# A change to a kernel

A Trainium2 kernel in raw Bass. Each change is traced through the code before it is run; then its result is given, and at the end why.

## The inputs

From the reference program:

~~~python
D_MODEL = 1024
BATCH = 1
SEQ = 1024
DEPTH = 1
RET_HEADS = 4
RET_DK = 128
RET_DV = 256
RET_CHUNK = 128
NSA_HEADS = 8
NSA_KV_GROUPS = 2
NSA_GROUP_HEADS = NSA_HEADS // NSA_KV_GROUPS
NSA_DK = 64
CMP_BLOCK = 32
CMP_STRIDE = 16
CMP_HIDDEN = 256
SEL_BLOCK = 64
SEL_TOPK = 8
WINDOW = 512
D_FF = 2816
CONV_W = 3
EPS = 1e-6
NEG = -1e30
FORCE = 1e9
IN_SIZES = (RET_HEADS * RET_DK, RET_HEADS * RET_DK, RET_HEADS * RET_DV, RET_HEADS * RET_DV,
            NSA_HEADS * NSA_DK,
            NSA_KV_GROUPS * NSA_DK, NSA_KV_GROUPS * NSA_DK, NSA_KV_GROUPS * NSA_DK,
            NSA_KV_GROUPS * NSA_DK, NSA_KV_GROUPS * NSA_DK, NSA_KV_GROUPS * NSA_DK,
            3 * NSA_HEADS, D_MODEL, D_MODEL)
N_IN = sum(IN_SIZES)
_first_inputs = first_inputs
_narrow_inputs = first_inputs
D_MIX = D_MODEL
D_RWKV = D_MIX // 2
D_S5 = D_MIX - D_RWKV
RWKV_HEAD = 64
N_RWKV_HEADS = D_RWKV // RWKV_HEAD
LORA_W = 64
LORA_A = 64
LORA_G = 128
S5_CH = 16
S5_STATE = 64
def setup_inputs(seed=0):
    out = dict(first_inputs(seed))
    for name, value in second_inputs(seed + 1).items():
        if name != "x":
            out[name + "_2"] = value
    return out
def setup_inputs(seed=0):
    import zlib
    import numpy as np
    out = dict(_drawn_inputs(seed))
    spreads = {}
    factors = {'cmp_b1_v': 3.581,
     'b_ada_2': 8.0,
     'rw_w2_2': 8.0,
     'rw_a0_2': 8.0,
     'rw_a2_2': 4.957,
     'rw_k_k_2': 23.07,
     'rw_k_a_2': 7.902,
     'rw_lnx_w_2': 32.166,
     'rw_lnx_b_2': 200.0,
     's5_a_re_2': 64.0,
     's5_a_im_2': 64.0,
     's5_log_dt_2': 64.0,
     's5_b_re_2': 64.0,
     's5_b_im_2': 64.0,
     's5_c_re_2': 64.0,
     's5_c_im_2': 64.0,
     's5_b_glu_2': 28.746,
     's5_gain_2': 24.631}
    for name, (base, spread) in spreads.items():
        noise = np.random.default_rng([zlib.crc32(name.encode()), seed]).standard_normal(out[name].shape)
        drawn = base * np.exp(spread * noise) if base else spread * noise
        out[name] = __import__('jax').numpy.asarray(drawn.astype(out[name].dtype))
    for name, factor in factors.items():
        out[name] = (out[name] * factor).astype(out[name].dtype)
    return out
~~~

## The kernel

This version passes the check below. Parts that the changes do not touch are left out, as marked.

~~~python
from contextlib import ExitStack, contextmanager
import numpy as np
import concourse.bass as bass
from concourse import mybir
P = 128
F32 = mybir.dt.float32
F32R = mybir.dt.float32r
ACT = mybir.ActivationFunctionType
ALU = mybir.AluOpType
AX = mybir.AxisListType.X
S = 1024
D = 1024
KD = D // P
NT = S // P
HALF = 512
NH = S // HALF
# ... lines 17 to 23 left out
RET_H, RET_DK, RET_DV = 4, 128, 256
NSA_H, NSA_G, NSA_D = 8, 2, 64
# ... lines 26 to 28 left out
N_KROWS = N_BLK + 2
WINDOW = 512
# ... lines 31 to 35 left out
GP = S5_G // 2
STEP = 8
NCK = S // STEP
KB = 1024
ARENA = 17 * KB
NORM_AT = 176
# ... lines 42 to 44 left out
    def at(self, name, kib, shape, dtype=F32):
        return self.nc.alloc_sbuf_tensor_at(name, shape, dtype, offset=ARENA + int(kib * KB))
@contextmanager
def phase(nc, names, banks=()):
    with ExitStack() as ctx:
        sems = {n: nc.alloc_semaphore(name=f"{n}_{nc.next_id()}") for n in names.split()}
        psum = {n: ctx.enter_context(nc.psum_tensor(f"{n}_{nc.next_id()}", shape, dt)) for n, shape, dt in banks}
# ... lines 52 to 58 left out
    def do(self, ins):
        self.n += 1
        ins.then_inc(self.sem, 1)
        return ins
# ... lines 63 to 78 left out
def pairs(eng, n, body, between=None):
    def both_parities(p):
        for b in range(2):
            body(p, b)
# ... lines 83 to 89 stand in the diff
    names += "acc_read0 acc_read1 vector_step scalar_step stored0 stored1 loaded0 loaded1 epilogue_a0 epilogue_a1 epilogue_b0 epilogue_b1 " + extra
    names += RMS_SEMS if norm else ""
# ... lines 92 to 100 stand in the diff
        if norm:
# ... lines 102 to 108 stand in the diff
                tiles, view = (KD, then) if u == n_units else (k_tiles, weight(u))
                sp.dma_start(raw[b][:, 0:tiles, :], view).then_inc(s[f"weight_loaded{b}"], 16)
        @block.gpsimd
        def _(pool):
# ... lines 113 to 119 stand in the diff
                pool.wait_ge(s[f"hi_done{b}"], nth(u))
                nc.gpsimd.tensor_tensor(w_lo[b][:, 0:tiles, :], raw[b][:, 0:tiles, :], w_hi[b][:, 0:tiles, :],
                                        ALU.subtract).then_inc(s[f"split_done{b}"], 1)
                if norm and u == norm.pool_unit:
                    norm.pool_part(pool)
        @block.tensor
        def _(pe):
            for u in range(n_units):
                b = u % 2
                if u >= ready_units:
# ... lines 130 to 135 stand in the diff
def pool_high(nc, out, x, one):
    return nc.gpsimd.tensor_tensor(out, x, one.unsqueeze(2).broadcast_to(x.shape), ALU.mult)
def three_pass(nc, acc, w_hi, w_lo, hi, lo, k_tiles, w_cols=slice(0, P), ready=None):
    last = None
# ... lines 140 to 142 left out
        last = tile_products(nc, acc, w_hi, w_lo, hi, lo, k, k_tiles, w_cols)
    return last
def tile_products(nc, acc, w_hi, w_lo, hi, lo, k, k_tiles, w_cols=slice(0, P), halves=NH):
    for i, (w, x) in enumerate(((w_hi, hi), (w_hi, lo), (w_lo, hi))):
        for t in range(halves):
            last = nc.tensor.matmul(acc[:, t, :], w[:, k, w_cols], x[:, k, t * HALF:(t + 1) * HALF],
                                    start=(k == 0 and i == 0), stop=(k == k_tiles - 1 and i == 2))
    return last
# ... lines 151 to 154 left out
PRM = {}
# ... lines 156 to 159 left out
    PRM[_name] = _row
    _row += _n
ADA = 256
PRM_ROWS = 2
PRM_COLS = ADA + 48 + 80
# ... lines 165 to 172 left out
        self.nc, self.env, self.ins = nc, env, ins
# ... lines 174 to 192 left out
        nc, env, stats = self.nc, self.env, self.stats
# ... lines 194 to 219 left out
        nc, env, stats = self.nc, self.env, self.stats
# ... lines 221 to 246 left out
            nc.vector.tensor_tensor(env["lo"][:, :, c], self.mid[i % 2][:], env["hi"][:, :, c], ALU.subtract).then_inc(s["lo_done"], 1)
# ... lines 248 to 262 left out
        nc.vector.tensor_copy(env["prm"][:, 0:PRM_ROWS * P], rows_ps.rearrange("p r c -> p (r c)")).then_inc(s["prm_done"], 1)
# ... lines 264 to 292 left out
def rms_programs(nc, mem, env, block, s, tot, name, at, tails, act_middle=None, ready_sums=None):
    xT, ones, ident = env["xT"], env["ones"], env["ident"]
    sq = [mem.at(f"{name}_sq{b}", at + 4 * b, [P, S]) for b in range(2)]
    sums = ready_sums or mem.at(f"{name}_sums", at + 8, [P, S])
# ... lines 297 to 302 left out
    def _(act):
        for k in range(0 if ready_sums else KD):
            b = k % 2
            if k >= 2:
                act.wait_ge(s["summed"], k - 1)
            nc.scalar.activation(sq[b][:], xT[:, k, :], ACT.Square).then_inc(s[f"squared{b}"], 1)
        act.wait_ge(s["norm_step"], 2)
        nc.scalar.activation(compact[:], compact[:], ACT.Sqrt).then_inc(s["root_done"], 1)
        act.wait_ge(s["root_turned"], 1)
        nc.scalar.activation(row[:], tot[0:NT, 1, 0:P], ACT.Copy).then_inc(s["row_done"], 1)
        if act_middle:
            act_middle(act)
        if act_tail:
            act_tail(act)
    @block.vector
    def _(dve):
        for k in range(0 if ready_sums else KD):
            dve.wait_ge(s[f"squared{k % 2}"], k // 2 + 1)
            if k == 0:
                nc.vector.tensor_copy(sums[:], sq[0][:]).then_inc(s["summed"], 1)
            else:
                dve.wait_ge(s["summed"], k)
                nc.vector.tensor_tensor(sums[:], sums[:], sq[k % 2][:], ALU.add).then_inc(s["summed"], 1)
        dve.wait_ge(s["total"], 1)
        steps = Steps(dve, s["norm_step"])
        steps.link(nc.vector.tensor_scalar(compact[:], tot[:, 0, 0:NT], 1.0 / D, EPS, ALU.mult, ALU.add))
        steps.do(nc.vector.reciprocal(compact[:], compact[:]))
        dve.wait_ge(s["rstd_done"], 1)
        dve_tail(dve)
# ... lines 332 to 349 left out
    def __init__(self, nc, mem, env, name, gain=None, scale=None, shift=None, sums=None):
        self.nc, self.mem, self.env, self.name, self.gain, self.scale, self.shift = nc, mem, env, name, gain, scale, shift
        self.sums = sums
    def programs(self, block, s, tot, at, act_middle=None):
        nc, prm, xT, gain, scale, shift = self.nc, self.env["prm"], self.env["xT"], self.gain, self.scale, self.shift
        hi = self.env["hi"]
# ... lines 356 to 380 left out
        nc, hi, lo = self.nc, self.env["hi"], self.env["lo"]
# ... lines 382 to 385 left out
        nc, hi, lo = self.nc, self.env["hi"], self.env["lo"]
        for k in range(1, KD):
            pool.wait_ge(self.s["hi_done"], k + 1)
            nc.gpsimd.tensor_tensor(lo[:, k, :], self.mid[k % 2][:], hi[:, k, :], ALU.subtract).then_inc(self.s["lo_done"], 1)
# ... lines 390 to 396 left out
        nc, prm, xT, hi = self.nc, self.env["prm"], self.env["xT"], self.env["hi"]
        ones, ident = self.env["ones"], self.env["ident"]
        gain, scale, shift, name = self.gain, self.scale, self.shift, self.name
# ... lines 400 to 403 left out
        first, second = compact[:, 0:NT], compact[:, NT:2 * NT]
# ... lines 405 to 421 left out
        def _(act):
            act.wait_ge(s["norm_step"], 7)
            nc.scalar.activation(compact[:], compact[:], ACT.Sqrt).then_inc(s["root_done"], 1)
            act.wait_ge(s["root_turned"], 1)
            nc.scalar.activation(row[:], tot[0:2 * NT, 1, 0:P], ACT.Copy).then_inc(s["row_done"], 1)
            act.wait_ge(s["ada_ready"], 2)
            for k in range(KD):
                act.wait_ge(s["mid_done"], k + 1)
                nc.scalar.activation(mid[k % 2][:], mid[k % 2][:], ACT.Identity, bias=prm[:, shift + k:shift + k + 1],
                                     scale=prm[:, scale + k:scale + k + 1]).then_inc(s["modulated"], 1)
                act.wait_ge(s["modulated"], k + 1)
                nc.scalar.activation(hi[:, k, :], mid[k % 2][:], ACT.Copy).then_inc(s["hi_done"], 1)
# ... lines 434 to 460 left out
def norm_out(nc, mem, env, name, gain, out, sums):
    xT, prm, ident, ones = env["xT"], env["prm"], env["ident"], env["ones"]
# ... lines 463 to 466 left out
    TURNS = 3
    banks = [("tot", [P, HALF], F32)] + [(f"turn{b}", [P, KD, P], F32) for b in range(TURNS)]
    with phase(nc, "gains_ready total norm_step root_done stored turned0 turned1 turned2 read0 read1 read2 ", banks) as (block, s, ps):
        tot = ps["tot"]
        @block.tensor
        def _(pe):
            for i in range(NT):
                last = nc.tensor.matmul(tot[:, i:i + 1], sums[:, i * P:(i + 1) * P], ones[:, 0:1], start=True, stop=True)
            last.then_inc(s["total"], 1)
            pe.wait_ge(s["gains_ready"], KD)
            for i in range(NT):
                b = i % TURNS
                if i >= TURNS:
                    pe.wait_ge(s[f"read{b}"], i // TURNS)
                for k in range(KD):
                    last = nc.tensor.matmul(ps[f"turn{b}"][:, k, :], xT[:, k, i * P:(i + 1) * P], diag[k][:], start=True, stop=True)
                last.then_inc(s[f"turned{b}"], 1)
        @block.vector
        def _(dve):
            for k in range(KD):
                nc.vector.tensor_scalar(diag[k][:], ident[:], prm[:, gain + k:gain + k + 1], None, ALU.mult).then_inc(s["gains_ready"], 1)
            steps = Steps(dve, s["norm_step"])
            dve.wait_ge(s["total"], 1)
            steps.link(nc.vector.tensor_scalar(compact[:], tot[:, 0:NT], 1.0 / D, EPS, ALU.mult, ALU.add))
            steps.do(nc.vector.reciprocal(compact[:], compact[:]))
            dve.wait_ge(s["root_done"], 1)
            for i in range(1, NT, 2):
                b = i % TURNS
                dve.wait_ge(s[f"turned{b}"], i // TURNS + 1)
                nc.vector.tensor_scalar(rows[i][:].rearrange("p (k f) -> p k f", k=KD), ps[f"turn{b}"][:], compact[:, i:i + 1], None,
                                        ALU.mult).then_inc(s[f"read{b}"], 1)
        @block.scalar
        def _(act):
            act.wait_ge(s["norm_step"], 2)
            nc.scalar.activation(compact[:], compact[:], ACT.Sqrt).then_inc(s["root_done"], 1)
            act.wait_ge(s["root_done"], 1)
            for i in range(0, NT, 2):
                b = i % TURNS
                act.wait_ge(s[f"turned{b}"], i // TURNS + 1)
                nc.scalar.activation(rows[i][:].rearrange("p (k f) -> p k f", k=KD), ps[f"turn{b}"][:], ACT.Copy,
                                     scale=compact[:, i:i + 1]).then_inc(s[f"read{b}"], 1)
        @block.sync
        def _(sp):
            for i in range(NT):
# ... lines 511 to 517 stand in the diff
        @block.scalar
        def _(act):
            for u in range(KD):
                act.wait_ge(s[f"acc_read{u % 2}"], u // 2 + 1)
                if u > 0:
                    act.wait_ge(s["sum_done"], u)
                nc.scalar.activation(sq[:], xT[:, u, :], ACT.Square).then_inc(s["square_done"], 1)
        @block.vector
        def _(dve):
# ... lines 527 to 537 left out
            def add_square(u):
                dve.wait_ge(s["square_done"], u + 1)
                if u == 0:
                    nc.vector.tensor_copy(sums[:], sq[:]).then_inc(s["sum_done"], 1)
                else:
                    dve.wait_ge(s["sum_done"], u)
                    nc.vector.tensor_tensor(sums[:], sums[:], sq[:], ALU.add).then_inc(s["sum_done"], 1)
            for u in range(KD):
# ... lines 546 to 552 stand in the diff
ADA_W = 2 * P
def feed_forward(nc, mem, env, name, up, down, kind, norm, sums, gate=None, w_ada=None):
    xT, prm, hi, lo = env["xT"], env["prm"], env["hi"], env["lo"]
    C = FT // 2
    at = 104
    raw = [mem.at(f"{name}_raw{b}", at + 4 * b, [P, KD, P]) for b in range(2)]
    w_hi = [mem.at(f"{name}_whi{b}", at + 8 + 4 * b, [P, KD, P], F32R) for b in range(2)]
    w_lo = [mem.at(f"{name}_wlo{b}", at + 16 + 4 * b, [P, KD, P], F32R) for b in range(2)]
# ... lines 561 to 578 left out
    banks = [(n, [P, NH, HALF], F32) for n in ("up0", "up1", "dn0", "dn1")]
    with phase(nc, names, banks) as (block, s, ps):
        acc = [ps["up0"], ps["up1"]]
# ... lines 582 to 646 left out
        def _(pool):
            def split_up(c, j):
                for i in range(2):
                    pool.wait_ge(s[f"up_done{i}"], 2 * c + j)
                    pool.wait_ge(s[f"up_hi{i}"], 2 * c + j + 1)
                    nc.gpsimd.tensor_tensor(w_lo[i][:], raw[i][:], w_hi[i][:], ALU.subtract).then_inc(s[f"up_split{i}"], 1)
            def split_down(d):
                pool.wait_ge(s["chunk_done"], d)
                pool.wait_ge(s["down_hi"], d + 1)
                nc.gpsimd.tensor_tensor(d_lo[:], d_raw[:], d_hi[:], ALU.subtract).then_inc(s["down_split"], 1)
            turns(pool, split_up, split_down, norm.pool_part)
# ... lines 658 to 871 left out
def projections_and_retention(nc, mem, env, w_in, projT, Y, s5d, N_, selT, ocmp, then, ins):
    prm, ident, hi, lo = env["prm"], env["ident"], env["hi"], env["lo"]
    N = len(PROJ_UNITS)
# ... lines 875 to 879 left out
    at = 104
    raw, w_hi, w_lo = mem.weights
# ... lines 882 to 892 left out
    col = mem.at("ret_col", 205, [P, 2 * RET_H])
# ... lines 894 to 934 left out
    before = mem.at("cmp_before", 196, [P, N_BLK, N_BLK])
# ... lines 936 to 953 left out
    banks = [("acc0", [P, NH, HALF], F32), ("acc1", [P, NH, HALF], F32), ("tot", [P, NH, HALF], F32), ("turn", [P, HALF], F32), ("s5", [P, HALF], F32)]
    with phase(nc, names, banks) as (block, s, ps):
        acc = [ps["acc0"], ps["acc1"]]
# ... lines 957 to 1820 left out
        self.nc, self.x, self.hi, self.lo = nc, x, hi, lo
    def programs(self, block, s, tot, at):
        nc, x, hi, lo = self.nc, self.x, self.hi, self.lo
        self.s = s
        @block.scalar
        def _(act):
            for k in range(KD):
                nc.scalar.activation(hi[:, k, :], x(k), ACT.Copy).then_inc(s["hi_done"], 1)
        @block.vector
        def _(dve):
            for k in range(KD):
                dve.wait_ge(s["hi_done"], k + 1)
                nc.vector.tensor_tensor(lo[:, k, :], x(k), hi[:, k, :], ALU.subtract).then_inc(s["lo_done"], 1)
# ... lines 1834 to 1842 left out
    low, blk = slice(0, NSA_D), slice(NSA_D, NSA_D + N_KROWS)
# ... lines 1844 to 1848 left out
    SEMS = "keys_in keys_high keys_rest edges_in query_in query_step query_split "
# ... lines 1850 to 1852 left out
        self.N, self.projT, self.selT, self.ins = N, projT, selT, ins
        self.one = mem.one
        self.raw = [mem.at(f"nsa_kraw{j}", 168 + 8 * j, [P, NSA_G, S]) for j in range(2)]
    def programs(self, block, s, tot, at):
        super().programs(block, s, tot, at)
        nc, N, raw, projT, ins = self.nc, self.N, self.raw, self.projT, self.ins
        rows = NSA_D + N_KROWS
        low = slice(0, NSA_D)
        @block.gpsimd
        def _(pool):
            for j, t in enumerate((KS, KW)):
                k = projT[t * P:(t + 1) * P, :].rearrange("(g d) t -> d g t", d=NSA_D)
                pool.dma_start(raw[j][low], k).then_inc(s["keys_in"], 16)
                pool.dma_start(raw[j][NSA_D:rows], ins[("k_krows", "k_wrows")[j]]).then_inc(s["keys_in"], 16)
            load_queries(nc, pool, N["qh"][0], projT, self.selT, ins, 0, s["query_in"])
            pool.dma_start(N["edges"][:], ins["k_edges"]).then_inc(s["edges_in"], 16)
            pool.dma_start(N["eye"][:], ins["k_ident"]).then_inc(s["edges_in"], 16)
            pool.wait_ge(s["edges_in"], 32)
        @block.scalar
        def _(act):
            act.wait_ge(s["lo_done"], KD)
            for j, (both_parts, blk) in enumerate(((N["ks_both"], N["ks_blk"]), (N["kw_both"], N["kw_blk"]))):
                act.wait_ge(s["keys_in"], 64)
                nc.scalar.activation(both_parts[low], raw[j][low], ACT.Copy).then_inc(s["keys_high"], 1)
                nc.scalar.activation(blk[0:rows], raw[j][0:rows], ACT.Copy).then_inc(s["keys_rest"], 1)
        @block.vector
        def _(dve):
            for j, both_parts in enumerate((N["ks_both"], N["kw_both"])):
                dve.wait_ge(s["keys_high"], j + 1)
                nc.vector.tensor_tensor(both_parts[NSA_D:P], raw[j][low], both_parts[low], ALU.subtract).then_inc(s["keys_rest"], 1)
# ... lines 1883 to 1904 left out
def nsa_attend(nc, mem, env, N, projT, selT, ocmp, then, ins):
    ident, hi, lo = env["ident"], env["hi"], env["lo"]
# ... lines 1907 to 1910 left out
    raw, w_hi, w_lo = (x[0][:, 0:4, :] for x in mem.weights)
    names = both("q_in q_split scores_done max_done exp_done inverted scaled grouped group_copied o_done o_read") + "o_in0 o_in1 o_in2 o_in3 o_in4 o_in5 o_in6 o_in7 vector_step pool_step weight_loaded weight_high weight_split"
    banks = [(f"sc{r}", [P, S], F32) for r in range(2)] + [(f"{n}{r}", [P, HALF], F32) for n in ("pt", "ob") for r in range(2)]
    JOBS = [(h, i, r) for h in range(NSA_H) for i in range(NT) for r in range(2)]
    NJ, PER_HEAD = len(JOBS), 2 * NT
    first = lambda i, r: 0 if r == 0 else max(0, i - WINDOW // P)
    tiles = lambda i, r: i + 1 - first(i, r)
    GROUPS, before = [], []
# ... lines 1919 to 1922 left out
    NG = len(GROUPS)
# ... lines 1924 to 1928 left out
        def _(sp):
            sp.dma_start(raw, then).then_inc(s["weight_loaded"], 16)
            for h in range(1, NSA_H):
                p, b = divmod(h, 2)
                before_it = p - 1 + b
                if before_it > 0:
                    sp.wait_ge(s[f"q_split{b}"], before_it)
                load_queries(nc, sp, qh[b], projT, selT, ins, h, s[f"q_in{b}"])
                if h == 1:
                    for i in range(NT):
                        sp.dma_start(N["o"][:, i, :], ocmp[:, i, :]).then_inc(s[f"o_in{i}"], 16)
# ... lines 1940 to 1952 left out
            nc.gpsimd.tensor_tensor(w_lo, raw, w_hi, ALU.subtract).then_inc(s["weight_split"], 1)
# ... lines 1954 to 2079 left out
def gated_epilogue(nc, mem, name, gate, store=None, other=None, split=None):
# ... lines 2081 to 2083 left out
    st = [mem.at(f"{name}_stage{b}", (128 if store is not None else 92) + 4 * b, [P, S]) for b in range(2)]
    halves = lambda x: x.rearrange("p (h t) -> p h t", h=NH)
    def epilogue(block, s, acc, ps):
# ... lines 2087 to 2104 left out
        def _(dve):
            def body(p, b):
# ... lines 2107 to 2112 left out
                if store is None:
# ... lines 2114 to 2121 left out
                    nc.vector.tensor_tensor(tile(m_lo), st[b][:], tile(m_hi), ALU.subtract).then_inc(s["vector_step"], 1)
                    dve.wait_ge(s["vector_step"], u + 1)
            pairs(dve, KD, body)
    return epilogue
L = 64
RWKV_TILES = 4
# ... lines 2128 to 2133 stand in the diff
        lora=mem.at("rw_lora", 202.5, [P, S]),
        glo=mem.at("rw_glo", 36, [P, S]),
        wa2=mem.at("rw_wa2", 197, [P, HALF]),
        g2=mem.at("rw_g2", 199, [P, HALF]),
# ... lines 2138 to 2146 left out
    sp.dma_start(rw["g2"][:], ins["rw_g2_2"].rearrange("a k n -> (a k) n")).then_inc(sem, 16)
    for name in ("masks", "eye2", "pick", "blockmeans", "blockones"):
        sp.dma_start(rw[name][:], ins[f"k_{name}"]).then_inc(sem, 16)
def rwkv_bank_uses():
    at, count = {}, {b: 0 for b in RWKV_BANKS}
    def use(banks, *key):
        for b in banks.split():
            at[(b, *key)] = count[b]
            count[b] += 1
# ... lines 2156 to 2161 left out
    T = RWKV_TILES
# ... lines 2163 to 2215 left out
    for c in range(9, 15):
        use("X0", "scan", T - 1, c)
    use("W0 W1", "y", T - 1)
    use("W0 W1", "mean", T - 1)
# ... lines 2220 to 2226 stand in the diff
    T, NL = RWKV_TILES, RWKV_LEVELS
    at = rwkv_bank_uses()
    GT, H, ST, eyew = (mem.at(f"rw_{n}", 4 * i, [P, 16, L]) for i, n in enumerate(("GT", "H", "ST", "eyew")))
    rh = mem.at("rw_rh", 16, [P, S])
    Y = [mem.at(f"rw_y{b}", 20 + 4 * b, [P, S]) for b in range(2)]
# ... lines 2232 to 2240 left out
    bonus = [big(f"bonus{b}", 160 + 4 * b) for b in range(3)]
    X0 = [mem.at(f"rw_X{g}", 172 + 2 * g, [P, 2, 2, 2, L]) for g in range(4)]
# ... lines 2243 to 2246 left out
    gate_w, gate_b = (mem.at(f"rw_gate_{n}", 128 + 4 * i, [P, S]) for i, n in enumerate("wb"))
    blockmeans, blockones, glo, lora, wa2, g2, eye2, pick, masks = (rw[n] for n in "blockmeans blockones glo lora wa2 g2 eye2 pick masks".split())
    neg_k, one_less = (mem.at(f"rw_{n}", 201.5 + 0.125 * i, [P, 4]) for i, n in enumerate(("neg_k", "one_less")))
    k16, v16 = (mem.at(f"rw_{n}", 201.75 + 0.125 * i, [P, 16]) for i, n in enumerate(("k16", "v16")))
    krow, vrow = (mem.at(f"rw_{n}", (196.5, 202)[i], [16, P]) for i, n in enumerate(("krow", "vrow")))
    col = lambda name, f: prm[:, PRM[name] + f:PRM[name] + f + 1]
# ... lines 2253 to 2264 stand in the diff
            if at[(b, *key)] > 0:
                eng.wait_ge(s[f"read_{b}"], at[(b, *key)])
        def written(eng, b, *key):
            eng.wait_ge(s[f"written_{b}"], at[(b, *key)] + 1)
        def taken(eng, b, *key):
            eng.wait_ge(s[f"read_{b}"], at[(b, *key)] + 1)
        @block.sync
        def _(sp):
            c = s["const_in"]
            for f in range(T):
# ... lines 2275 to 2279 left out
                sp.dma_start(k[:], zT[(f + ZK) * P:(f + ZK + 1) * P, :]).then_inc(s["key_in"], 16)
# ... lines 2281 to 2283 left out
                for dst, t in ((R[f % 2], ZR), (v, ZV)):
                    sp.dma_start(dst[:], zT[(f + t) * P:(f + t + 1) * P, :]).then_inc(s["z_in"], 16)
# ... lines 2286 to 2294 stand in the diff
            def half_products(name, f, w, x):
                for t in range(NH):
                    free(pe, f"W{t}", name, f)
                    nc.tensor.matmul(W[:, t, :], w, x[:, halves[t]], start=True, stop=True).then_inc(s[f"written_W{t}"], 1)
# ... lines 2299 to 2316 left out
            def spread(name, f, x):
# ... lines 2318 to 2490 left out
            def deviations(f):
                taken(pe, "X1", "var_row", f)
                spread("spread", f, vrow)
# ... lines 2494 to 2501 stand in the diff
                        scan(f - 1, n + 1)
                    if f + 1 < T:
# ... lines 2504 to 2581 left out
                if f > 0:
                    gates(f - 1)
            for c in range(9, 15):
# ... lines 2585 to 2597 stand in the diff
                for t in range(NH):
                    written(act, f"W{t}", "decay", f)
                    nc.scalar.activation(sig[:, halves[t]], W[:, t, :], ACT.Sigmoid, bias=col("rw_w0_2", f)).then_inc(s[f"read_W{t}"], 1)
            def rate(f):
                for t in range(NH):
                    written(act, f"W{t}", "rate", f)
                    nc.scalar.activation(a[:, halves[t]], W[:, t, :], ACT.Sigmoid, bias=col("rw_a0_2", f)).then_inc(s[f"read_W{t}"], 1)
# ... lines 2605 to 2659 left out
            def affine(f):
                for t in range(NH):
# ... lines 2662 to 2669 stand in the diff
                nc.scalar.activation(tile_of(hi, f), Y[f % 2][:], ACT.Copy).then_inc(s["high"], 1)
            def between(f, n2, i):
# ... lines 2672 to 2707 left out
            for f in range(T):
# ... lines 2709 to 2724 left out
                inverse(f, 1)
                solved(f, 1)
# ... lines 2727 to 2732 stand in the diff
            weighed_gate(T - 1, 1)
            row("var_row", T - 1, vrow)
            for t in range(NH):
                act.wait_ge(s["y_last"], t + 1)
                nc.scalar.activation(hi[:, T - 1, halves[t]], Y[(T - 1) % 2][:, halves[t]], ACT.Copy).then_inc(s["high"], 1)
        @block.gpsimd
        def _(pool):
# ... lines 2740 to 2774 left out
            def low(f):
                pool.wait_ge(s["high"], f + 1)
                nc.gpsimd.tensor_tensor(tile_of(lo, f), Y[f % 2][:], tile_of(hi, f), ALU.subtract).then_inc(s["low"], 1)
# ... lines 2778 to 2780 left out
            for f in range(T):
# ... lines 2782 to 2784 left out
                if f > 1:
                    low(f - 2)
                if f + 1 < T:
                    decay_before(f + 1)
# ... lines 2789 to 2799 stand in the diff
            tt = lambda o, x, y, op: nc.vector.tensor_tensor(o, x, y, op)
            def running(f):
# ... lines 2802 to 2860 left out
            def transitions(f, n2):
                n, bank = ("Q", QB) if n2 else ("X", X)
# ... lines 2863 to 2889 left out
            def y_inverse(f):
                written(dve, "X1", "var", f)
                nc.vector.tensor_scalar(v16[:], X[:, 1, 0:16], 64e-5, None, ALU.add).then_inc(s["read_X1"], 1)
                taken(dve, "X1", "var", f)
                nc.vector.reciprocal(v16[:], v16[:]).then_inc(s["y_inv"], 1)
            def scaled(f):
                for t in range(NH):
                    written(dve, f"W{t}", "spread", f)
# ... lines 2898 to 2905 stand in the diff
                    written(dve, f"W{t}", "gate", f)
                    tt(Y[f % 2][:, halves[t]], Y[f % 2][:, halves[t]], W[:, t, :], ALU.mult).then_inc(s[f"read_W{t}"], 1)
            nc.vector.tensor_scalar(neg_k[:], prm[:, PRM["rw_k_k_2"]:PRM["rw_k_k_2"] + 4], -1.0, None, ALU.mult)
            nc.vector.tensor_scalar(one_less[:], prm[:, PRM["rw_k_a_2"]:PRM["rw_k_a_2"] + 4], -1.0, 1.0, ALU.mult, ALU.add).then_inc(s["consts_done"], 1)
# ... lines 2910 to 2996 left out
            dve.wait_ge(s["y_squared"], T)
            for t in range(NH):
# ... lines 2999 to 3004 stand in the diff
                taken(dve, f"W{t}", "spread", T - 1)
                tt(y[:, halves[t]], y[:, halves[t]], gate_b[:, halves[t]], ALU.add).then_inc(s["y_last"], 1)
            for t in range(NH):
                dve.wait_ge(s["high"], T + t)
                tt(lo[:, T - 1, halves[t]], y[:, halves[t]], hi[:, T - 1, halves[t]], ALU.subtract).then_inc(s["low"], 1)
def projections2_and_s5(nc, mem, env, w_in2, proj2T, uperm, yperm, xsave, gated, gate_rs, s5d, sums, rw, ins):
    prm, hi, lo, xT = env["prm"], env["hi"], env["lo"], env["xT"]
    units = list(range(UU, N_PROJ2)) + [ZLO, ZG] + list(range(ZLO))
    opened = {ZLO: rw["lora"], ZG: rw["glo"]}
    N, NU, NG = N_PROJ2 + 4, N_PROJ2 - UU, 4
# ... lines 3015 to 3019 left out
    zz = mem.at("glu_zz", 136, [P, NG, S])
# ... lines 3021 to 3026 left out
    rs = mem.at("glu_rs", 24, [P, S])
    compact = mem.at("glu_compact", 28, [P, NT])
    row = mem.at("glu_row", 28.5, [NT, P])
    raw = [mem.at(f"proj2_raw{b}", 104 + 4 * b, [P, KD, P]) for b in range(2)]
    w_hi = [mem.at(f"proj2_whi{b}", 112 + 4 * b, [P, KD, P], F32R) for b in range(2)]
    w_lo = [mem.at(f"proj2_wlo{b}", 120 + 4 * b, [P, KD, P], F32R) for b in range(2)]
# ... lines 3033 to 3045 left out
    W = mem.at("s5_W", 184, [P, 2, GP, NCK])
    norm = TwoNorms(nc, mem, env, "norm_mix2", gain=PRM["norm_final"], scale=ADA + 8, shift=ADA, sums=sums)
# ... lines 3048 to 3055 left out
    banks = [("acc0", [P, NH, HALF], F32), ("acc1", [P, NH, HALF], F32), ("tot", [P, NH, HALF], F32), ("zy", [P, NH, HALF], F32)]
    with phase(nc, names, banks) as (block, s, ps):
        acc = [ps["acc0"], ps["acc1"]]
# ... lines 3059 to 3275 left out
        def _(dve):
# ... lines 3277 to 3357 left out
            nc.vector.tensor_scalar(compact[:], ps["tot"][:, 0, 0:NT], 1.0 / HALF, EPS, ALU.mult, ALU.add).then_inc(s["gate_inverse"], 1)
            dve.wait_ge(s["gate_inverse"], 1)
# ... lines 3360 to 3366 stand in the diff
        self.zz = mem.at("mix2_gated", 136, [P, 4, S])
        self.rs = mem.at("mix2_rs", 152, [P, S])
    def load(self, sp, sem):
# ... lines 3370 to 3397 stand in the diff
    h = np.arange(RET_H, dtype=f)
    lg = np.log1p(-np.exp2(-5.0 - h)).astype(f)
    pos = np.arange(P, dtype=f)
    diff = pos[None, :] - pos[:, None]
    scale = f(RET_DK) ** f(-0.5)
# ... lines 3403 to 3452 left out
def build(nc, ins, out):
    mem = Memory(nc)
    env = dict(
        xT=mem.at("xT", 0, [P, KD, S]),
        prm=mem.at("prm", 32, [P, PRM_COLS]),
        ident=mem.at("ident", 34, [P, P]),
        ones=mem.at("ones", 35, [P, P]),
        hi=mem.at("h_hi", 40, [P, KD, S], F32R),
        lo=mem.at("h_lo", 72, [P, KD, S], F32R),
    )
    mem.one = env["ones"][:, 0:1]
    mem.weights = [[mem.at(f"{n}{b}", at + 4 * b, [P, KD, P], F32 if n == "raw" else F32R) for b in range(2)]
                   for n, at in (("raw", 104), ("whi", 112), ("wlo", 120))]
    h = (env["hi"], env["lo"])
    scratch = lambda name, shape: nc.dram_tensor(name, shape, F32, kind="Internal").ap()
    projT = scratch("projT", [N_PROJ * P, S])
    proj2T = scratch("proj2T", [N_PROJ2 * P, S])
# ... lines 3470 to 3480 left out
    Y = [mem.at(f"ret_Y{h}", 136 + 8 * h, [P, 2, S]) for h in range(RET_H)]
    N = nsa_buffers(mem)
    projections_and_retention(nc, mem, env, w_in, projT, Y, s5d, N, selT, ocmp, columns(ins["w_ret_o"], KD)(0), ins)
    gemm(nc, mem, "ret_out", KD, KD, columns(ins["w_ret_o"], KD), h,
         gated_epilogue(nc, mem, "ret_out", projT[GA * P:(GA + KD) * P, :], store=yaT),
         norm=SplitTilesAndKeys(nc, mem, lambda k: Y[k // 2][:, k % 2, :], env["hi"], env["lo"], N, projT, selT, ins), first=1,
         extra=SplitTilesAndKeys.SEMS)
# ... lines 3488 to 3491 left out
    sums, sums_g = (mem.at(f"square_sums{i}", (36, 202.5)[i], [P, S]) for i in range(2))
# ... lines 3493 to 3495 left out
    feed_forward(nc, mem, env, "ffn", lambda i, f: up[:, :, bass.ds(f * P + i * FT * P, P)], rows(ins["w_down"]), "conv",
                 SplitNorm(nc, mem, env, "norm_ffn", gain=PRM["norm_ffn"], sums=sums), [(None, sums), (PRM["norm_final"], sums_g)],
                 w_ada=ins["w_ada_2"].rearrange("a (k p) n -> (a p) k n", p=P))
    w_in2 = ins["w_in_2"].rearrange("a (k p) n -> (a p) k n", p=P)
# ... lines 3500 to 3507 stand in the diff
    norm_out(nc, mem, env, "final", PRM["final_gain_2"], out, sums)
def kernel(**inputs):
# ... lines 3510 to 3520 left out
~~~

## The check

Each version is built for the chip and then run in the instruction-level simulator with its race detector on. The run must end, and the outputs must be finite and agree with the reference within bounds. A version can fail by a data race, a semaphore race, a deadlock, NaN or inf, wrong values, a read of memory that it has not written, or a refusal by the build. The simulator fills memory that was never written with NaN and refuses most reads of bytes that still belong to an earlier tile.

## Change 1, to the kernel above

~~~diff
--- before.py
+++ after.py
@@ -83,7 +83,7 @@
     repeat(eng, n // 2, both_parities, between)
     if n % 2:
         body(n // 2, 0)
-def gemm(nc, mem, name, n_units, k_tiles, weight, rhs, epilogue, extra="", norm=None, first=None, then=None):
+def gemm(nc, mem, name, n_units, k_tiles, weight, rhs, epilogue, extra="", norm=None, first=None, then=None, begun=False):
     order = (1, 0) if first == 1 else (0, 1)
     raw, w_hi, w_lo = ([x[b] for b in order] for x in mem.weights)
     names = "weight_loaded0 weight_loaded1 hi_done0 hi_done1 split_done0 split_done1 products_done0 products_done1 "
@@ -92,9 +92,11 @@
     banks = [(n, [P, NH, HALF], F32) for n in ("acc0", "acc1", "tot")[0:3 if norm else 2]]
     hi, lo = rhs
     last_unit = n_units + (1 if then is not None else 0)
-    ready_units = 0 if first is None else 1
+    ready_units = 2 if begun else 0 if first is None else 1
     def nth(u):
-        return u // 2 + 1 - (ready_units if u % 2 == 0 else 0)
+        return u // 2 if begun else u // 2 + 1 - (ready_units if u % 2 == 0 else 0)
+    def loads(u):
+        return nth(u) - (1 if begun and u % 2 == 0 else 0)
     assert then is None or n_units % 2 == 0
     with phase(nc, names, banks) as (block, s, ps):
         acc = [ps["acc0"], ps["acc1"]]
@@ -102,7 +104,7 @@
             norm.programs(block, s, ps["tot"], NORM_AT)
         @block.sync
         def _(sp):
-            for u in range(ready_units, last_unit):
+            for u in range(ready_units + (1 if begun else 0), last_unit):
                 b = u % 2
                 if u >= 2 and nth(u) > 1:
                     sp.wait_ge(s[f"split_done{b}"], nth(u) - 1)
@@ -113,7 +115,8 @@
             for u in range(ready_units, last_unit):
                 b = u % 2
                 tiles = KD if u == n_units else k_tiles
-                pool.wait_ge(s[f"weight_loaded{b}"], 16 * nth(u))
+                if loads(u) > 0:
+                    pool.wait_ge(s[f"weight_loaded{b}"], 16 * loads(u))
                 if u >= 2:
                     pool.wait_ge(s[f"products_done{b}"], u // 2)
                 pool_high(nc, w_hi[b][:, 0:tiles, :], raw[b][:, 0:tiles, :], mem.one).then_inc(s[f"hi_done{b}"], 1)
@@ -130,6 +133,11 @@
                     pe.wait_ge(s[f"split_done{b}"], nth(u))
                 if u >= 2:
                     pe.wait_ge(s[f"acc_read{b}"], u // 2)
+                if begun and u < 2:
+                    for k in BEGUN_REST:
+                        last = tile_products(nc, acc[b], w_hi[b], w_lo[b], hi, lo, k, k_tiles)
+                    last.then_inc(s[f"products_done{b}"], 1)
+                    continue
                 ready = (lambda k: norm.ready(pe, k)) if norm and u == 0 else None
                 three_pass(nc, acc[b], w_hi[b], w_lo[b], hi, lo, k_tiles, ready=ready).then_inc(s[f"products_done{b}"], 1)
         epilogue(block, s, acc, ps)
@@ -511,7 +519,7 @@
                 sp.wait_ge(s[f"read{i % TURNS}"], i // TURNS + 1)
                 sp.dma_start(o[i], rows[i][:]).then_inc(s["stored"], 16)
             sp.wait_ge(s["stored"], 16 * NT)
-def residual_gemm(nc, mem, env, name, weight, rhs, k_tiles, first, sums, gate=None, norm=None):
+def residual_gemm(nc, mem, env, name, weight, rhs, k_tiles, first, sums, gate=None, norm=None, begun=False):
     xT, prm = env["xT"], env["prm"]
     sq = mem.at(f"{name}_sq", 202.5, [P, S])
     def epilogue(block, s, acc, ps):
@@ -546,7 +554,7 @@
                 add(u)
                 add_square(u)
     gemm(nc, mem, name, KD, k_tiles, weight, rhs, epilogue, extra="square_done sum_done " + (norm.SEMS if norm else ""), first=first,
-         norm=norm)
+         norm=norm, begun=begun)
 def columns(w, k_tiles):
     v = w.rearrange("a (k p) n -> (a p) k n", p=P)
     return lambda u: v[:, :, bass.ds(u * P, P)]
@@ -2128,6 +2136,8 @@
 RWKV_LEVELS = 5
 DECAY = float(np.exp(-0.5))
 LAST_SCAN = (2, 4, 6, 7, 9, 10, 13)
+BEGUN_IN_SCAN = ((0, 0, 0), (0, 0, 1), (0, 1, 0), (0, 1, 1), (1, 0, 0), (1, 0, 1))
+BEGUN_REST = (3, 7)
 RWKV_BANKS = [f"{n}{b}" for n in "XWPQ" for b in range(2)]
 def rwkv_buffers(mem):
     return dict(
@@ -2220,7 +2230,10 @@
     use("X1", "var", T - 1)
     use("X1", "var_row", T - 1)
     use("W0 W1", "spread", T - 1)
-    use("P0 P1", "last_gate", T - 1)
+    use("X0", "last_gate", T - 1, 0)
+    use("X0", "last_gate", T - 1, 1)
+    use("P0 P1", "begun", 0)
+    use("Q0 Q1", "begun", 1)
     return at
 def rwkv(nc, mem, env, zT, rw, ins, then, channel):
     prm, ident, hi, lo, xT = env["prm"], env["ident"], env["hi"], env["lo"], env["xT"]
@@ -2253,12 +2266,13 @@
     tile_of = lambda x, f: x[:, f, :]
     rows = [slice(0, L), slice(L, P)]
     halves = [slice(t * HALF, (t + 1) * HALF) for t in range(NH)]
-    raw, w_hi, w_lo = (x[0] for x in mem.weights)
-    names = "weight_loaded weight_high weight_split channel_in " + " ".join(f"written_{b} read_{b}" for b in RWKV_BANKS) + (
+    raw = [mem.weights[0][0], mem.at("rw_next_raw", 156, [P, KD, P])]
+    w_hi, w_lo = mem.weights[1], mem.weights[2]
+    names = "weight_loaded weight_high weight_split channel_in rows_scaled gain_on channel_high channel_low " + " ".join(f"written_{b} read_{b}" for b in RWKV_BANKS) + (
         " const_in z_in consts_done decay_done rate_done keys_raw keys_squared cs_done excl_done e1_done e2_done"
         " excl_exp mix_done bonus_rhs keys_inv keys_root keys_used keys_done r_done bb_done kb_done a_done k_done key_in qt_done eyew_done"
         " st_done y_squared y_inv y_root y_affine y_bonus y_last gate_weighed high low vector_step pool_step")
-    banks = [(n, [P, 2, HALF], F32) for n in "XWPQ"]
+    banks = [(n, [P, 2, HALF], F32) for n in "PQXW"]
     with phase(nc, names, banks) as (block, s, ps):
         X, W, PB, QB = (ps[n] for n in "XWPQ")
         def free(eng, b, *key):
@@ -2286,9 +2300,14 @@
             for b in ("Q0", "Q1"):
                 written(sp, b, "m", T - 1, 3)
             taken(sp, "X1", "rn", T - 2, 1)
-            sp.dma_start(raw[:], then).then_inc(s["weight_loaded"], 16)
+            sp.dma_start(raw[0][:], then(0)).then_inc(s["weight_loaded"], 16)
+            sp.wait_ge(s["weight_loaded"], 16)
             channel.load(sp, s["channel_in"])
-            sp.wait_ge(s["channel_in"], 32)
+            sp.dma_start(raw[1][:], then(1)).then_inc(s["weight_loaded"], 16)
+            sp.wait_ge(s["weight_split"], 1)
+            sp.wait_ge(s["weight_loaded"], 32)
+            sp.dma_start(raw[0][:], then(2)).then_inc(s["weight_loaded"], 16)
+            sp.wait_ge(s["weight_loaded"], 48)
         CONSTS = 16 * 2
         @block.tensor
         def _(pe):
@@ -2494,8 +2513,22 @@
             def gates(f):
                 half_products("gate", f, g2[:, f * P:(f + 1) * P], glo)
             def last_gate(f, t):
-                free(pe, f"P{t}", "last_gate", f)
-                nc.tensor.matmul(PB[:, t, :], g2[:, f * P:(f + 1) * P], glo[:, halves[t]], start=True, stop=True).then_inc(s[f"written_P{t}"], 1)
+                free(pe, "X0", "last_gate", f, t)
+                nc.tensor.matmul(X[:, 0, :], g2[:, f * P:(f + 1) * P], glo[:, halves[t]], start=True, stop=True).then_inc(s["written_X0"], 1)
+            def begun(u, k, part=range(NH)):
+                n, bank = (("P", PB), ("Q", QB))[u]
+                if k == 0:
+                    for t in part:
+                        free(pe, f"{n}{t}", "begun", u)
+                    pe.wait_ge(s["weight_split"], u + 1)
+                    pe.wait_ge(s["low"], 2)
+                if k == 2:
+                    pe.wait_ge(s["low"], 3)
+                if k > 3:
+                    pe.wait_ge(s["channel_low"], k - 3)
+                for t in part:
+                    for i, (w, x) in enumerate(((w_hi[u], hi), (w_hi[u], lo), (w_lo[u], hi))):
+                        nc.tensor.matmul(bank[:, t, :], w[:, k, :], x[:, k, halves[t]], start=(k == 0 and i == 0), stop=False, skip_group_check=True)
             def between(f, n2, n):
                 if n2 == 0:
                     if f > 0 and n < 14:
@@ -2585,13 +2618,21 @@
                 scan(T - 1, c)
                 if c == 11:
                     outputs(T - 1, 0)
+                u, kt, t = BEGUN_IN_SCAN[c - 9]
+                begun(u, kt, (t,))
             outputs(T - 1, 1)
+            begun(1, 1)
             means(T - 1)
             last_gate(T - 1, 0)
             variances(T - 1)
             last_gate(T - 1, 1)
+            begun(0, 2)
             var_row(T - 1)
             deviations(T - 1)
+            begun(1, 2)
+            for kt in (4, 5, 6):
+                for u in range(2):
+                    begun(u, kt)
         @block.scalar
         def _(act):
             def decay(f):
@@ -2662,8 +2703,8 @@
                     taken(act, f"W{t}", "spread", f)
                 nc.scalar.activation(Y[f % 2][:], Y[f % 2][:], ACT.Identity, bias=col("rw_lnx_b_2", f), scale=col("rw_lnx_w_2", f)).then_inc(s["y_affine"], 1)
             def weighed_gate(f, t):
-                written(act, f"P{t}", "last_gate", f)
-                nc.scalar.activation(gate_w[:, halves[t]], PB[:, t, :], ACT.Copy, scale=col("rw_lnx_w_2", f)).then_inc(s["gate_weighed"], 1)
+                written(act, "X0", "last_gate", f, t)
+                nc.scalar.activation(gate_w[:, halves[t]], X[:, 0, :], ACT.Copy, scale=col("rw_lnx_w_2", f)).then_inc(s["gate_weighed"], 1)
             def high(f):
                 for t in range(NH):
                     taken(act, f"W{t}", "gate", f)
@@ -2727,6 +2768,14 @@
                 if f > 0:
                     affine(f - 1)
             high(T - 2)
+            for b in ("X0", "X1"):
+                written(act, b, "rn", T - 1, 1)
+            for j in range(4):
+                c = PRM["s5_gain_2"] + j
+                act.wait_ge(s["rows_scaled"], j + 1)
+                nc.scalar.activation(channel.zz[:, j, :], channel.zz[:, j, :], ACT.Copy, scale=prm[:, c:c + 1]).then_inc(s["gain_on"], 1)
+                act.wait_ge(s["gain_on"], j + 1)
+                nc.scalar.activation(hi[:, 4 + j, :], channel.zz[:, j, :], ACT.Copy).then_inc(s["channel_high"], 1)
             squares(T - 1)
             weighed_gate(T - 1, 0)
             y_root(T - 1)
@@ -2789,11 +2838,25 @@
                     scaled(f + 1)
                 if f > 0:
                     with_bonus(f - 1)
-            pool.wait_ge(s["weight_loaded"], 16)
-            pool_high(nc, w_hi[:], raw[:], mem.one).then_inc(s["weight_high"], 1)
-            pool.wait_ge(s["weight_high"], 1)
-            nc.gpsimd.tensor_tensor(w_lo[:], raw[:], w_hi[:], ALU.subtract).then_inc(s["weight_split"], 1)
+            for u in range(2):
+                pool.wait_ge(s["weight_loaded"], 16 * u + 16)
+                pool_high(nc, w_hi[u][:], raw[u][:], mem.one).then_inc(s["weight_high"], 1)
+                pool.wait_ge(s["weight_high"], u + 1)
+                nc.gpsimd.tensor_tensor(w_lo[u][:], raw[u][:], w_hi[u][:], ALU.subtract).then_inc(s["weight_split"], 1)
+            pool.wait_ge(s["channel_in"], 32)
+            for j in range(4):
+                nc.gpsimd.tensor_tensor(channel.zz[:, j, :], channel.zz[:, j, :], channel.rs[:], ALU.mult).then_inc(s["rows_scaled"], 1)
             low(T - 2)
+            for b in ("X0", "X1"):
+                written(pool, b, "rn", T - 1, 1)
+            for b in ("Q0", "Q1"):
+                written(pool, b, "gh", T - 1, 1)
+            for j in range(4):
+                if j == 3:
+                    for t in range(NH):
+                        written(pool, f"W{t}", "spread", T - 1)
+                pool.wait_ge(s["channel_high"], j + 1)
+                nc.gpsimd.tensor_tensor(lo[:, 4 + j, :], channel.zz[:, j, :], hi[:, 4 + j, :], ALU.subtract).then_inc(s["channel_low"], 1)
         @block.vector
         def _(dve):
             st = Steps(dve, s["vector_step"])
@@ -2898,8 +2961,8 @@
                     tt(Y[f % 2][:, halves[t]], Y[f % 2][:, halves[t]], W[:, t, :], ALU.mult).then_inc(s[f"read_W{t}"], 1)
             def gated_bonus(f, t):
                 dve.wait_ge(s["gate_weighed"], t + 1)
-                st.do(nc.vector.scalar_tensor_tensor(out=gate_b[:, halves[t]], in0=bonus[f % 3][:, halves[t]], scalar=col("rw_lnx_b_2", f),
-                                                     in1=PB[:, t, :], op0=ALU.add, op1=ALU.mult))
+                nc.vector.scalar_tensor_tensor(out=gate_b[:, halves[t]], in0=bonus[f % 3][:, halves[t]], scalar=col("rw_lnx_b_2", f),
+                                               in1=X[:, 0, :], op0=ALU.add, op1=ALU.mult).then_inc(s["read_X0"], 1)
             def gated(f):
                 dve.wait_ge(s["y_bonus"], f + 1)
                 for t in range(NH):
@@ -2999,6 +3062,7 @@
                 dve.wait_ge(s["gate_weighed"], t + 1)
                 st.do(tt(y[:, halves[t]], y[:, halves[t]], gate_w[:, halves[t]], ALU.mult))
             st.wait()
+            taken(dve, "X0", "last_gate", T - 1, 1)
             for t in range(NH):
                 written(dve, f"W{t}", "spread", T - 1)
                 tt(y[:, halves[t]], y[:, halves[t]], W[:, t, :], ALU.mult).then_inc(s[f"read_W{t}"], 1)
@@ -3360,7 +3424,7 @@
             nc.vector.reciprocal(compact[:], compact[:]).then_inc(s["gate_inverse"], 1)
             read(N - 1)
 class GatedTiles:
-    SEMS = "x_back0 x_back1 gated_scaled "
+    SEMS = "x_back0 x_back1 "
     pool_unit = 1
     def __init__(self, nc, mem, env, gated, gate_rs, xsave):
         self.nc, self.env, self.gated, self.gate_rs, self.xsave = nc, env, gated, gate_rs, xsave
@@ -3370,28 +3434,15 @@
         sp.dma_start(self.zz[:], self.gated).then_inc(sem, 16)
         sp.dma_start(self.rs[:], self.gate_rs).then_inc(sem, 16)
     def programs(self, block, s, tot, at):
-        nc, prm, hi, lo, zz, rs, xT = self.nc, self.env["prm"], self.env["hi"], self.env["lo"], self.zz, self.rs, self.env["xT"]
-        self.s = s
+        xT = self.env["xT"]
         @block.scalar
         def _(act):
             for i in range(2):
                 act.dma_start(xT[:, 4 * i:4 * i + 4, :], self.xsave[:, 4 * i:4 * i + 4, :]).then_inc(s[f"x_back{i}"], 16)
-            for k in range(4):
-                act.wait_ge(s["gated_scaled"], k + 1)
-                nc.scalar.activation(hi[:, 4 + k, :], zz[:, k, :], ACT.Copy).then_inc(s["hi_done"], 1)
-        @block.vector
-        def _(dve):
-            for k in range(4):
-                c = PRM["s5_gain_2"] + k
-                nc.vector.scalar_tensor_tensor(out=zz[:, k, :], in0=zz[:, k, :], scalar=prm[:, c:c + 1], in1=rs[:],
-                                               op0=ALU.mult, op1=ALU.mult).then_inc(s["gated_scaled"], 1)
-                dve.wait_ge(s["hi_done"], k + 1)
-                nc.vector.tensor_tensor(lo[:, 4 + k, :], zz[:, k, :], hi[:, 4 + k, :], ALU.subtract).then_inc(s["lo_done"], 1)
     def pool_part(self, pool):
         pass
     def ready(self, pe, k):
-        if k >= 4:
-            pe.wait_ge(self.s["lo_done"], k - 3)
+        pass
 def constants():
     f = np.float32
     c = {"k_ident": np.eye(P, dtype=f)}
@@ -3500,8 +3551,8 @@
     rw = rwkv_buffers(mem)
     projections2_and_s5(nc, mem, env, w_in2, proj2T, uperm, yperm, xsave, gated, gate_rs, s5d, (sums, sums_g), rw, ins)
     channel = GatedTiles(nc, mem, env, gated, gate_rs, xsave)
-    rwkv(nc, mem, env, proj2T, rw, ins, columns(ins["w_out_2"], KD)(0), channel)
-    residual_gemm(nc, mem, env, "mix2_out", columns(ins["w_out_2"], KD), h, KD, 0, sums, gate=ADA + 16, norm=channel)
+    rwkv(nc, mem, env, proj2T, rw, ins, columns(ins["w_out_2"], KD), channel)
+    residual_gemm(nc, mem, env, "mix2_out", columns(ins["w_out_2"], KD), h, KD, 0, sums, gate=ADA + 16, norm=channel, begun=True)
     up2 = [ins[n].rearrange("a (k p) n -> (a p) k n", p=P) for n in ("ffn_w_gate_2", "ffn_w_up_2")]
     feed_forward(nc, mem, env, "ffn2", lambda i, f: up2[i][:, :, bass.ds(f * P, P)], rows(ins["ffn_w_down_2"]), "silu",
                  SplitNorm(nc, mem, env, "norm_ffn2", scale=ADA + 32, shift=ADA + 24, sums=sums), [(None, sums)], gate=ADA + 40)
~~~

### Trace

1. The hunks in order.
 - `gemm`: `begun` sets `ready_units = 2`, `nth(u) = u // 2`, adds `loads(u)`, starts the sync loop at u=3, makes the pool wait conditional, and gives PE a branch over `BEGUN_REST` for u<2.
 - `residual_gemm` passes `begun` on.
 - Constants `BEGUN_IN_SCAN` and `BEGUN_REST = (3, 7)`.
 - Bank uses: `last_gate` moves to X0 twice; `begun` is added on P0 P1 and Q0 Q1.
 - `rwkv` buffers: `raw[1]` at 156 KiB, both slots of `w_hi`/`w_lo`, new semaphores, bank order "PQXW".
 - Sync: three weight loads plus the channel load.
 - PE: `last_gate` on X0, and `begun`.
 - Scalar: `weighed_gate` on X0; gain and high parts of the channel.
 - Pool: two splits, row scaling, channel low parts.
 - Vector: `gated_bonus` on X0, plus a `taken`.
 - `GatedTiles` loses its scaling blocks. `build` passes a function for `then`.

2. Counts in `gemm` with `begun`, KD = 8 units. Units 0 and 1 need no load or split. Pool runs u=2..7.
 - u=2: `loads(2)` = 1-1 = 0, so no wait; `raw[0]` was filled by `then(2)`, and sync ended rwkv on `wait_ge(s["weight_loaded"], 48)`.
 - u=3: `loads(3)` = 1, wait 16; sync issues u=3 first, since range starts at 3, with `nth(3) > 1` false. `raw[1]` is at 108 KiB, and this load belongs to the phase after rwkv's.
 - u=4: sync waits `split_done0` ≥ 1, pool waits 16·1.
 - u=6: sync waits 2, pool waits 32. u=7: `nth`=3, sync waits 2, pool waits 48.
 PE at u=2 waits `split_done0` ≥ 1 and `acc_read0` ≥ 1. Pool at u=2 waits `products_done0` ≥ 1. All counts agree.

3. Are the accumulators physically the banks PB and QB? Rwkv now allocates P, Q, X, W in that order, two banks each; `gemm` allocates acc0, acc1, tot, with norm given. If both phases start from an empty PSUM, acc0 = P and acc1 = Q. The unpacking `(ps[n] for n in "XWPQ")` is by name, so the order change alters nothing else.

4. Products per unit: k 0..7. Scan covers u0: k=0 (t0,t1), k=1 (t0,t1); u1: k=0 (t0,t1). Then `begun(1, 1)`, `begun(0, 2)`, `begun(1, 2)`, and 4, 5, 6 for both. `BEGUN_REST` gives 3 and 7. Each unit has every k once. In gemm `start=(k == 0 and i == 0)` is false for 3 and 7, and stop comes at k=7, i=2.
 The start bits hold: the Trainium skill's page on PSUM says first_mm clears the bits of its 2 KiB bank only, and each t is its own bank, so the t0 and t1 starts do not disturb one another. Will the builder or simulator accept a group left open across phases? The rwkv matmuls carry `skip_group_check=True`; the gemm ones do not, for a group whose start was in another tensor. The printed lines show no rule. The written bits are physical and persist, so the sum itself continues.

5. Bank readiness. `begun(u, 0, (t,))` calls `free` with `at[(b, "begun", u)]`, the use counts of P and Q banks after all uses. P's prior use `last_gate` is gone, so the counts still end with the last real use. During scan T-1, c=9..14, are P or Q written again by the PE afterwards? `use("X0", "scan", T - 1, c)` places the scan in X0; `outputs(T-1, 0/1)`, means and spread use W. Uses of P, Q in lines 2163–2215 precede c=9. `use` order has y on W, mean on W, var on X1, var_row X1, spread W. No P/Q use follows. The existing P `last_gate` ran only after the scan, and Q was idle then as well.

6. X0 order. Uses run scan 9..14, then last_gate 0, last_gate 1. PE issues `last_gate(.,0)` with `free` waiting on `read_X0` = count before. Scan reads increment `read_X0`. Then last_gate 1 waits one more read, supplied by `gated_bonus(.,0)` only; `weighed_gate` increments `gate_weighed`, not `read_X0`. `gated_bonus` waits `gate_weighed` ≥ t+1, so ACT's read is finished before DVE's and before reuse. One increment per use. The former P free also needed none after. Deadlock test: ACT's `weighed_gate(T-1, 1)` comes after `y_root`; PE passes `last_gate(.,1)` before var_row, after `variances`. DVE must run `gated_bonus(.,0)` before anything that depends on PE after last_gate 1. DVE's order lies in lines 2910–2996; PE after it does var_row, which needs `y_inverse`/`y_root`. ACT order: squares, weighed_gate 0, y_root, weighed_gate 1. y_root needs y_inv from DVE on "var", which PE writes before last_gate 1. If DVE does gated_bonus 0, then gated_bonus 1, then y_inverse, the second waits for `gate_weighed` 2, which ACT gives after y_root, which needs y_inv: but that order would already have deadlocked in the passing code, with the same ACT order. With gated_bonus 0, y_inverse, gated_bonus 1, PE is satisfied. With y_inverse first: it needs only var, fine.

7. `gated_bonus` no longer increments `vector_step` through `st.do`. Its readers of gate_b: the final `tt(... gate_b ...)`. `taken(dve, "X0", "last_gate", T - 1, 1)` now covers both. `st.wait()` covers counted steps only, and `st.n` is by `do`. Consistent.

8. `low` waits. `begun` k=0 waits `low` ≥ 2 for tiles 0 and 1; k=2 waits 3. Who raises low? `low(f-2)` inside pool f=2,3, then `low(T-2)` = third, all on pool. k=0 reads tile 0 and k=1 tile 1: covered, and lo implies hi. The last low comes from DVE after; low 3 cannot be met by DVE earlier, since its step waits `high` ≥ T, and ACT's highs... `high` T-1 does not itself await low(2). Could DVE's `low` increment stand in for pool's low(2)? DVE reaches it after `written(W, "spread", T-1)`, which follows PE's begun(0,2), which waited low ≥ 3. So order holds for the wait; `begun(0,2)` precedes deviations on PE.

9. Deadlock through weights. PE in scan c=9 waits `weight_split` ≥ 1, low ≥ 2; pool reaches splits after its f loop, including the bonus of f=T-2. Sync's then(0) waits `m`, T-1, 3 on Q and `rn` T-2; these precede scan 9. Next, `wait weight_loaded 16`, channel load, then(1), then wait split 1. PE waits split 2 at c=13. Pool's `channel_in` 32 is then met. Pool then does low(2), then waits X0/X1 rn (T-1,1), and Q gh: written before c=9. For j=3 it waits W spread, which PE writes in deviations; PE needs `channel_low` for k=4,5,6: values 1,2,3, after deviations. So j=3 gates only 4, unused in rwkv. `low` for pool needs high(T-2) from ACT: before its channel block. ACT waits `rows_scaled`, supplied by pool before low(2). Pool low(2) waits `high` 3, ACT's preceding high. No cycle.

10. Memory of the channel. `zz` at 136..152, `rs` 152..156, `raw[1]` 156..160; bonus starts 160. These regions were written from sync in the old code for zz and rs after the same waits; only 156..160 is new. Its owner is in left-out lines 2232–2240. Likewise `w_hi[1]` 116..120, `w_lo[1]` 124..128; gate_w and gate_b are 128..136. Old slots at 104, 112, 120 were loaded under these waits. Whoever owns 116, 124 and 156 is left out; the waits `rn`, T-2, 1 and `m`, T-1, 3 were chosen for the neighbours, and then(1) runs after a weight load completes besides. hi tiles 4..7 are 56..72 KiB, lo tiles 88..104: rwkv buffers there are also unseen; the waits on `rn` (T-1,1), Q `gh` and W spread match tile reuse, and lo tile 7 (100..104) waits for spread, apparently last.

11. ACT writes hi 4..7 after only X rn. The old last-phase work (scan, outputs) may read operands at 56..72; unseen. Next, does ACT's in-place zz scaling wait on pool: `rows_scaled` j+1, yes; hi read waits `gain_on`; pool's lo reads after `channel_high`. Across phases: `BEGUN_REST` k=7 needs lo tile 7, finished by the phase end. `channel.rs` read follows `channel_in` 32. `x_back` writes xT: env 0..32 KiB, the same place as before, in the next phase.

12. The three semaphore loads on `weight_loaded`: the second is issued after wait 16, the third after wait 32. No mixing. `channel_in` has two DMAs waited at 32. raw[0] rewrite waits split 1, which follows both pool reads. The number of semaphores grows by four, from roughly seventy; the core has 256, of which some are reserved.

13. Weighing: every printed count closes. Riskiest is the carried accumulation in P and Q, closed by the name-order change and separate 2 KiB banks, then the new slots at 116, 124, 156 and tiles 4..7, whose owners are not printed but whose writes are fenced by specific waits. The forecast is a pass, with the left-out owners and the open group as the remaining risk.

Verdict before the run: it passes the check (chance of passing: 70 in 100).

### Result

The version read memory that it had not written, or went out of bounds.

~~~text
RuntimeError: Attempt to read data for psum tensor acc0_24979 (id: 31) accessed memory that's potentially conflicting with
  - P_18462 (line 51, 
~~~

## Trying a fix

The message, cut after "line 51", says that a read through acc0_24979 touches bytes belonging to P_18462. Line 51 is where `phase` allocates PSUM tensors. `rwkv` writes k = 0, 1, 2, 4, 5, 6 into P and Q; its phase ends, and `gemm` allocates acc0 and acc1 over them. The products of `BEGUN_REST` have `start` false, so the first one reads acc0 to add to it, before acc0 has been written. Matching addresses do not hand over ownership. Change 1's `begun` branch set this off; acc1 over Q has the same slip. A repair can keep one pair of tensors alive through both phases, hence allocation in `build`. The opening products skip group checking while the closing ones do not; removing the skip lets both halves form one checked group.

~~~diff
--- before.py
+++ after.py
@@ -90,5 +90,5 @@
     names += "acc_read0 acc_read1 vector_step scalar_step stored0 stored1 loaded0 loaded1 epilogue_a0 epilogue_a1 epilogue_b0 epilogue_b1 " + extra
     names += RMS_SEMS if norm else ""
-    banks = [(n, [P, NH, HALF], F32) for n in ("acc0", "acc1", "tot")[0:3 if norm else 2]]
+    banks = [(n, [P, NH, HALF], F32) for n in ("acc0", "acc1", "tot")[2 if begun else 0:3 if norm else 2]]
     hi, lo = rhs
     last_unit = n_units + (1 if then is not None else 0)
@@ -100,4 +100,6 @@
     assert then is None or n_units % 2 == 0
     with phase(nc, names, banks) as (block, s, ps):
+        if begun:
+            ps.update(zip(("acc0", "acc1"), begun))
         acc = [ps["acc0"], ps["acc1"]]
         if norm:
@@ -2236,5 +2238,5 @@
     use("Q0 Q1", "begun", 1)
     return at
-def rwkv(nc, mem, env, zT, rw, ins, then, channel):
+def rwkv(nc, mem, env, zT, rw, ins, then, channel, held):
     prm, ident, hi, lo, xT = env["prm"], env["ident"], env["hi"], env["lo"], env["xT"]
     T, NL = RWKV_TILES, RWKV_LEVELS
@@ -2273,6 +2275,7 @@
         " excl_exp mix_done bonus_rhs keys_inv keys_root keys_used keys_done r_done bb_done kb_done a_done k_done key_in qt_done eyew_done"
         " st_done y_squared y_inv y_root y_affine y_bonus y_last gate_weighed high low vector_step pool_step")
-    banks = [(n, [P, 2, HALF], F32) for n in "PQXW"]
+    banks = [(n, [P, 2, HALF], F32) for n in "XW"]
     with phase(nc, names, banks) as (block, s, ps):
+        ps.update(zip("PQ", held))
         X, W, PB, QB = (ps[n] for n in "XWPQ")
         def free(eng, b, *key):
@@ -2529,5 +2532,5 @@
                 for t in part:
                     for i, (w, x) in enumerate(((w_hi[u], hi), (w_hi[u], lo), (w_lo[u], hi))):
-                        nc.tensor.matmul(bank[:, t, :], w[:, k, :], x[:, k, halves[t]], start=(k == 0 and i == 0), stop=False, skip_group_check=True)
+                        nc.tensor.matmul(bank[:, t, :], w[:, k, :], x[:, k, halves[t]], start=(k == 0 and i == 0), stop=False)
             def between(f, n2, n):
                 if n2 == 0:
@@ -3552,6 +3555,8 @@
     projections2_and_s5(nc, mem, env, w_in2, proj2T, uperm, yperm, xsave, gated, gate_rs, s5d, (sums, sums_g), rw, ins)
     channel = GatedTiles(nc, mem, env, gated, gate_rs, xsave)
-    rwkv(nc, mem, env, proj2T, rw, ins, columns(ins["w_out_2"], KD), channel)
-    residual_gemm(nc, mem, env, "mix2_out", columns(ins["w_out_2"], KD), h, KD, 0, sums, gate=ADA + 16, norm=channel, begun=True)
+    with ExitStack() as ctx:
+        held = [ctx.enter_context(nc.psum_tensor(f"begun{u}_{nc.next_id()}", [P, NH, HALF], F32)) for u in range(2)]
+        rwkv(nc, mem, env, proj2T, rw, ins, columns(ins["w_out_2"], KD), channel, held)
+        residual_gemm(nc, mem, env, "mix2_out", columns(ins["w_out_2"], KD), h, KD, 0, sums, gate=ADA + 16, norm=channel, begun=held)
     up2 = [ins[n].rearrange("a (k p) n -> (a p) k n", p=P) for n in ("ffn_w_gate_2", "ffn_w_up_2")]
     feed_forward(nc, mem, env, "ffn2", lambda i, f: up2[i][:, :, bass.ds(f * P, P)], rows(ins["ffn_w_down_2"]), "silu",
~~~

Both phases now name the same two tensors, so the adding read finds its own bytes. PSUM holds four banks in `held` plus four for X and W in `rwkv`, eight in all; `gemm` adds two for tot, six in all. The mapping given by `phase` is likely the dict `psum`, which `update` needs. The new risk is a group left open over the phase boundary, now checked at both ends, and values that the first error hid. A pass is more likely than not. Chance of passing: 77 in 100.

The patched version passed the check.

The run confirms that the check no longer objects once the two tensors are held through both phases; the patched version was not run on a chip. The products and waits are those of change 1, and by the order of allocation the sums most likely lie in the same banks, so a chip would run the same program. The patch therefore only quiets the check, by giving the bytes one owner. Dropping `skip_group_check=True` was not tested alone. The first try names the first product of `BEGUN_REST` as the reader; the message names no instruction, so that is likely, not shown. That `ps` takes `update` was guessed from left-out lines.

## Why change 1 failed

The deciding rule is the check's own: a read of bytes that still belong to an earlier tile is refused, and the message applies it to PSUM. A product with a false start counts as such a read where the written bit is set, since there it adds to what its output holds.

Before the change, `gemm` began every sum itself with `start=(k == 0 and i == 0)`, so no accumulator needed bytes from an earlier phase.

The Trainium skill's page on PSUM says that data and bits persist, even across executes, and no printed line writes those banks in between. On a chip the sum should continue (not run), so only the checker objects.

The trace in hindsight. Step 3 asked whether `acc0` equals P physically and stopped at the address. Ownership was assumed to follow the address, although `ctx.enter_context(nc.psum_tensor(...))` ends P with rwkv's phase.

Step 4 saw the open group and wrote "The printed lines show no rule", then "The written bits are physical and persist, so the sum itself continues". The first quotation is false, because the printed check does hold a rule that bears on the open sum, the one on bytes of an earlier tile. The second answers for the chip, not for the checker. It looked for a group rule and never treated a matmul with a false start as a read. The question to ask of every moved access, who wrote these bytes under this name, was not put to `acc0`.

Step 13 repeated the mistake by closing the riskiest access with bank order. Step 12's "roughly seventy" semaphores recounts to 58 before and 62 after among rwkv's names.

To carry over. When a PSUM sum is begun in one allocation scope and finished in another, check that one tensor stays allocated across both. A matmul with a false start adds to its output where the written bit is set, so it depends on the old bytes, and matching addresses do not give the new name the old tensor's bytes in this simulator. The check states its rule for most reads of bytes that still belong to an earlier tile, not for PSUM sums alone; a sum that sets its own start on the first product does not depend on the old bytes.
